# A change to a kernel

A Trainium2 kernel in raw Bass. Each change is traced through the code before it is run; then its result is given, and at the end why.

## The inputs

From the reference program:

~~~python
D_MODEL = 1024
BATCH = 1
SEQ = 256
DEPTH = 1
GRID_W = 64
CTX_LEN = 256
M_HEADS = 8
M_QK_DIM = 64
M_V_DIM = 128
M_QK = M_HEADS * M_QK_DIM
M_V = M_HEADS * M_V_DIM
M_CHUNK = 64
H_HEADS = 8
H_K_DIM = 128
H_V_DIM = 128
H_K = H_HEADS * H_K_DIM
H_V = H_HEADS * H_V_DIM
H_CHUNK = 16
FFN_HIDDEN = 2816
N_MOD = 9
EPS = 1e-6
PROJ_SIZES = (M_QK, M_QK, M_V, M_V, 2 * M_HEADS, 2 * M_HEADS,
              H_K, 2 * H_K, H_V, H_V, D_MODEL, D_MODEL)
DEPTH_2 = 2
D_FF = 2816
NSA_HEADS = 8
NSA_GROUPS = 2
NSA_HPG = NSA_HEADS // NSA_GROUPS
NSA_DH = 64
CMP_BLOCK = 32
CMP_STRIDE = 16
CMP_HIDDEN = 256
SEL_BLOCK = 64
SEL_TOPN = 16
WINDOW = 512
Q_BLOCK = 64
GLA_HEADS = 4
GLA_DK = 128
GLA_DV = 256
GLA_RANK = 16
GLA_TAU = 16.0
GLA_CHUNK = 64
REL_BUCKETS = 32
REL_MAX_DIST = 1024
NEG = -1e30
D_IN = sum(W_IN_SPLITS)
_drawn_inputs = setup_inputs
def setup_inputs(seed=0):
    out = dict(first_inputs(seed))
    for name, value in second_inputs(seed + 1).items():
        if name != "x":
            out[name + "_2"] = value
    return out
def setup_inputs(seed=0):
    import zlib
    import numpy as np
    out = dict(_drawn_inputs(seed))
    spreads = {}
    factors = {'mlstm_norm': 4.247,
     'hgrn_lb_logits': 5.844,
     'hgrn_norm': 2.743,
     'cmp_pos_k_2': 4.309,
     'gla_a_b_2': 2.905,
     'ffn2_norm': 3.015}
    for name, (base, spread) in spreads.items():
        noise = np.random.default_rng([zlib.crc32(name.encode()), seed]).standard_normal(out[name].shape)
        drawn = base * np.exp(spread * noise) if base else spread * noise
        out[name] = jnp.asarray(drawn.astype(out[name].dtype))
    for name, factor in factors.items():
        out[name] = (out[name] * factor).astype(out[name].dtype)
    return out
~~~

## The kernel

This version passes the check below. Parts that the changes do not touch are left out, as marked.

~~~python
import math
import numpy as np
import concourse.bass as bass
from concourse import mybir
from contextlib import ExitStack
F32 = mybir.dt.float32
F32R = mybir.dt.float32r
I32 = mybir.dt.int32
ALU = mybir.AluOpType
ACT = mybir.ActivationFunctionType
AX = mybir.AxisListType
P = 128
D = 1024
KD = D // P
S = 256
ST = S // P
F = 2816
FT = F // P
N = 512
CW = 4
FIRST = 16512
SLOTS = 4
EPS = 1e-6
MODS = (0, 1, 3, 4, 6, 7, 2, 5, 8)
def build(nc, t, out):
    ctx = ExitStack()
    with ctx:
        def sb(name, shape, dt=F32):
            return ctx.enter_context(nc.sbuf_tensor(name, shape, dt))
        def sem(name):
            return ctx.enter_context(nc.semaphore(name))
        ring = sb("ring", [P, SLOTS, CW, N])
        xT = sb("xT", [P, KD, 2 * S])
        ARENA = 26 * 1024
        arena = sb("arena", [P, ARENA])
        AT_XT = FIRST + 4 * SLOTS * CW * N
        AT_ARENA = AT_XT + 4 * KD * 2 * S
# ... lines 38 to 40 left out
        xT_r = parts("xT_parts", AT_XT, KD, 2 * S)
        X = sb("X", [P, 2 * ST, D])
        xn = sb("xn", [P, 2, D])
        ident = sb("ident", [P, P])
        cT = sb("cT", [P, KD, 2])
        scT = sb("scT", [P, KD, 2])
        gains = sb("gains", [P, 3, KD])
        pick = sb("pick", [2, 2, P])
# ... lines 49 to 58 stand in the diff
            size = int(np.prod(shape))
            assert at + size <= ARENA
            v = arena[0:parts, at:at + size]
            if len(shape) == 2:
                return v.rearrange("p (a b) -> p a b", b=shape[1])
            if len(shape) == 3:
                return v.rearrange("p (a b c) -> p a b c", b=shape[1], c=shape[2])
# ... lines 66 to 72 stand in the diff
        high = parts("ring_high", AT_ARENA + 4 * 17408, SLOTS, CW * N)
# ... lines 74 to 82 left out
        def x_low(nt, k, t_, parts=False):
            if nt == 4:
                return (xTl_r if parts else xTl)[:, k, t_ * P:(t_ + 1) * P]
            return (xT_r if parts else xT)[:, k, S + t_ * P:S + (t_ + 1) * P]
# ... lines 87 to 94 left out
        gmx = room(13344, ST, D)
# ... lines 96 to 101 stand in the diff
        kh = room(11264, 4, 2 * S)
# ... lines 103 to 128 left out
        gains2 = sb("gains2", [P, 6, KD])
# ... lines 130 to 159 left out
        pair = [ctx.enter_context(nc.psum_tensor(f"pair{i}", [P, 2, N], F32)) for i in range(4)]
        bank = [pair[i // 2][:, i % 2, :] for i in range(8)]
        acc, trb, misc = bank[0:4], bank[4:6], bank[6:8]
        loaded = [sem(f"chunk_loaded{i}") for i in range(SLOTS)]
        read = [sem(f"chunk_read{i}") for i in range(SLOTS)]
        high_ready = sem("high_parts")
# ... lines 166 to 171 left out
        g_read = sem("hidden_parts_read")
        dn_full = sem("down_products")
        up4_full = sem("wide_up_products")
        sil4_done = sem("wide_sil_done")
        prod4_done = sem("wide_hidden")
        gh4_done = sem("wide_hidden_high")
        gl4_done = sem("wide_hidden_low")
        g4_read = sem("wide_hidden_read")
# ... lines 180 to 183 left out
        evac = [sem(f"evacuated{i}") for i in range(4)]
        tr_full = sem("transposed")
        tr_out = sem("transposed_out")
        sc_done = sem("sc_done")
        bc_full = sem("gate_rows_broadcast")
# ... lines 189 to 198 stand in the diff
        rows_b = sem("gate_rows_log")
# ... lines 200 to 234 left out
        out_done = sem("out_done")
# ... lines 236 to 245 left out
        y_done = sem("merged")
        ones_set = sem("ones_set")
        dve_seq = sem("vector_step")
        act_seq = sem("scalar_step")
        NCH = t["stream"].shape[0]
        block = ctx.enter_context(nc.Block())
        class Count:
# ... lines 253 to 259 stand in the diff
        def down_bank(nt, t_, n):
            return bank[4 + t_ if n == 0 else t_] if nt == 4 else bank[4 + 2 * t_ + n]
        BLOCK = FT + FT // 2
        def ffn_order(nt):
# ... lines 264 to 266 left out
            for f in range(FT):
                order.append(("up", f))
# ... lines 269 to 274 stand in the diff
            return sum(low_on(n) == low_on(j) for n in range(j))
        BLOCK_LOWS = [sum(low_on(n) == e for n in range(BLOCK)) for e in range(2)]
        def up(v, i, per):
            return v if i is None else v + i * per
        @block.sync
        def _(sp):
            for j in range(SLOTS):
                sp.dma_start(ring[:, j], t["stream"][j]).then_inc(loaded[j], 16)
# ... lines 283 to 291 left out
        def _(pe):
# ... lines 293 to 308 left out
            def mm3(o, lh, ll, wl, wh, start, stop, inc=None):
                mm(o, lh, wl, start, False)
                mm(o, ll, wh, False, False)
                mm(o, lh, wh, False, stop, inc)
# ... lines 313 to 326 left out
            def modulation():
# ... lines 328 to 353 left out
                def spread(g):
                    n = c.acc + g
                    pe.wait_ge(evac[n % 4], n // 4 + 1)
                    for r in range(2 if g < 2 else 1):
                        if c.bc >= 2:
                            pe.wait_ge(bc_out, c.bc - 1)
# ... lines 360 to 364 left out
                    spread(g - 1)
# ... lines 366 to 389 stand in the diff
                settled()
                def weights(j, i, width):
                    slot = (c.chunk + j) % SLOTS
                    at = slice(i * width, (i + 1) * width)
                    return ring_r[:, slot].rearrange("p a b -> p (a b)")[:, at], high[:, slot, at]
                def up_tile(j, f):
# ... lines 396 to 406 stand in the diff
                            if nt == 4:
                                x = xT_r[:, k, 0:T]
# ... lines 409 to 414 left out
                            else:
                                mm(o[:, 0:T], wl, xT_r[:, k, 0:T], False, False)
                                mm(o[:, :], wh, xT_r[:, k, :], False, k == KD - 1, inc)
# ... lines 418 to 439 stand in the diff
                c.chunk += BLOCK
# ... lines 441 to 444 left out
            def down(nt, kt, src):
                for n in range(2):
                    for k in range(kt):
                        q = n * kt + k
                        ch = c.chunk + q // CW
# ... lines 450 to 465 left out
            def settled():
                for n in range(c.acc - 4, c.acc):
                    pe.wait_ge(evac[n % 4], n // 4 + 1)
            def dense_tokens(groups, tiles, src, width=N):
                for g in range(groups):
                    for n, t_ in enumerate(tiles):
                        group_tile(c.acc, c.chunk, n == 0, n == len(tiles) - 1,
                                   lambda k: src[:, k, t_ * P:(t_ + 1) * P], width)
                        c.acc += 1
                    c.chunk += 2
# ... lines 476 to 557 left out
            def branch_out(src):
# ... lines 559 to 561 left out
                dense_tokens(2, range(2), hT)
            def mix_out():
# ... lines 564 to 570 stand in the diff
                for l, B in enumerate(LEVELS):
# ... lines 572 to 666 left out
            def attention():
# ... lines 668 to 714 left out
                        turn(h - 1)
# ... lines 716 to 724 stand in the diff
                dense_features(0, S)
                bank_wait(c.acc)
                for k in range(KD):
                    if k % CW == 0:
                        chunk_wait(c.chunk + k // CW)
# ... lines 730 to 761 left out
                        c.acc += 1
# ... lines 763 to 785 stand in the diff
        @block.scalar
        def _(act):
            c = Count()
            def step(ins):
                c.seq += 1
                ins.then_inc(act_seq, 1)
                act.wait_ge(act_seq, c.seq)
# ... lines 793 to 803 left out
            def modulation():
# ... lines 805 to 807 left out
                for g in range(6):
                    for r in range(2 if g < 2 else 1):
                        act.wait_ge(bc_full, c.bc + 1)
                        slot = 3 if r else g // 2
                        act.activation(gateB[:, slot, (g % 2) * N:(g % 2 + 1) * N], misc[c.bc % 2][:, :], ACT.Copy,
# ... lines 813 to 843 stand in the diff
                        act.wait_ge(g4_read, f - 1)
                    act.activation(gh4[:, f % 2, :], gT[:, f, :], ACT.Copy).then_inc(gh4_done, 1)
                def gate_wide(f):
                    act.wait_ge(up4_full, f + 1)
                    if f >= 2:
                        act.wait_ge(prod4_done, f - 1)
                    act.activation(sil4[:, f % 2, :], pair[f % 2][:, 0, :], ACT.Silu).then_inc(sil4_done, 1)
                def cross_copy(f):
                    act.wait_ge(up_full, c.f + f + 1)
                    if f >= 2:
                        act.wait_ge(both_done, c.f + f - 1)
                    act.activation(cross[:, f % 2, :, :], pair[f % 2][:, :, S:2 * S], ACT.Copy).then_inc(cross_done, 1)
                def gate(f):
                    act.wait_ge(both_done, c.f + f + 1)
# ... lines 858 to 889 stand in the diff
                for j in range(4):
                    act.wait_ge(acc_full, c.acc + 1)
                    act.activation(km[:, j, :], acc[c.acc % 4][:, :], ACT.Identity,
                                   bias=bF[:, 4 + j:5 + j]).then_inc(evac[c.acc % 4], 1)
# ... lines 894 to 933 left out
            def hgrn():
# ... lines 935 to 940 left out
                for hg in range(2):
# ... lines 942 to 948 left out
                    for d in range(2):
# ... lines 950 to 970 left out
                        for j in range(4):
# ... lines 972 to 974 left out
                            else:
                                act.activation(E[:, 1, j, :], cum[:, j, 0, 0:S], ACT.Exp, scale=-1.0,
                                               bias=cum[:, j, 0, S:S + 1])
# ... lines 978 to 985 left out
                for n in (c.acc - 2, c.acc - 1):
                    act.wait_ge(evac[n % 4], n // 4 + 1)
                c.acc += 4
                head_norm(ACT.Silu, Hx, gx)
# ... lines 990 to 995 stand in the diff
            def head_norm(func, src, gate, heads=H):
                c.hn += 1
                act.activation(Pm[:, 0:2, :, :].rearrange("p a b c -> p (a b c)"),
                               src.rearrange("p a b -> p (a b)"), ACT.Square).then_inc(hn_sq, 1)
                act.wait_ge(hn_var, c.hn)
                act.activation(ssq[:, 0:2 * heads], ssq[:, 0:2 * heads], ACT.Sqrt).then_inc(hn_sd, 1)
                settled()
                act.activation(gate, gate, func).then_inc(hn_gate, 1)
            def attention():
                def exps(h):
                    act.wait_ge(ns_m, c.ns + h + 1)
                    L = Lb[:, h % 2, :]
                    for i, (lo, hi) in enumerate(SEGMENTS):
                        ins = act.activation(L[:, lo:hi], L[:, lo:hi], ACT.Exp, bias=mx[:, h % 2, i:i + 1],
                                             accum_out=sm[:, h % 2, i:i + 1])
# ... lines 1011 to 1017 left out
                def output(h):
# ... lines 1019 to 1021 left out
                    act.activation(oaT[f, j, :], misc[h % 2][f, 0:S], ACT.Copy).then_inc(ns_h, 1)
                for h in range(H + 3):
                    if h < H:
                        exps(h)
                    if 2 <= h < H + 2:
                        turned(h - 2)
                    if h >= 3:
# ... lines 1029 to 1039 stand in the diff
                act.dma_start(ab, t["ab"][l]).then_inc(layer_in, 16)
                act.dma_start(gainC, t["ggain"][l:l + 1].to_broadcast([P, D])).then_inc(layer_in, 16)
# ... lines 1042 to 1068 left out
                def take(dst, n, func=ACT.Copy):
                    act.wait_ge(acc_full, c.acc + 1)
                    g, t_ = divmod(n, 2)
                    act.activation(dst[:, t_, g * N:(g + 1) * N], acc[c.acc % 4][:, :],
                                   func).then_inc(evac[c.acc % 4], 1)
# ... lines 1074 to 1077 left out
                settled()
                head_norm(ACT.Silu, Hx, rx, 4)
# ... lines 1080 to 1103 stand in the diff
            def step(ins):
                c.seq += 1
                ins.then_inc(dve_seq, 1)
                dve.wait_ge(dve_seq, c.seq)
            def modulation():
# ... lines 1109 to 1136 left out
                dve.wait_ge(tr_out, c.tr)
                dve.wait_ge(more_consts, MORE_CONSTS)
                for u, (s, r) in enumerate(((0, 0), (0, 1), (1, 0), (1, 1), (2, 0))):
                    dve.scalar_tensor_tensor(out=normA[:, u, :], in0=modT[:, (2 * s + 1) * 8:(2 * s + 2) * 8, r],
# ... lines 1141 to 1183 stand in the diff
                    c.fstep += 1
                    ins.then_inc(f_step, 1)
                    dve.wait_ge(f_step, c.fstep)
                def low(j):
# ... lines 1188 to 1190 left out
                    dve.wait_ge(high_ready, c.high + j + 1)
# ... lines 1192 to 1234 left out
                c.high += BLOCK
                c.block += 1
# ... lines 1237 to 1248 stand in the diff
                    c.turn = 1 - c.turn
                    part = tmp[:, c.turn, :]
                    ins = dve.tensor_tensor(out=part, in0=src, in1=gateB[:, slot_of(t_), cols], op=ALU.mult)
                    if out_of is None:
                        step(ins)
                    else:
                        ins.then_inc(evac[out_of % 4], 1)
                        dve.wait_ge(evac[out_of % 4], out_of // 4 + 1)
                    dve.tensor_tensor(out=X[:, t_, cols], in0=X[:, t_, cols], in1=part,
                                      op=ALU.add).then_inc(resid, 1)
# ... lines 1259 to 1314 left out
                def weights(h):
                    for d in range(2):
                        dve.wait_ge(d_done, 2 * h + d + 1)
                        a = 2 * (h % 2)
                        Q = Pm[:, a + d, :, :]
                        lat = acc[a][:, :].rearrange("p (a b) -> p a b", b=S)
                        cx = acc[a + 1][:, :].rearrange("p (a b) -> p a b", b=S)
                        lo, hi = (0, S) if d == 0 else (0, P)
                        dve.tensor_tensor(out=Q[:, 0, lo:hi], in0=lat[:, 0, lo:hi], in1=Q[:, 0, lo:hi], op=ALU.mult)
                        lo, hi = (P, S) if d == 0 else (0, S)
                        dve.tensor_tensor(out=Q[:, 1, lo:hi], in0=lat[:, 1, lo:hi], in1=Q[:, 1, lo:hi], op=ALU.mult)
                        dve.tensor_tensor(out=Q[:, 2:4, :], in0=cx, in1=Q[:, 2:4, :], op=ALU.mult).then_inc(p_done, 1)
# ... lines 1327 to 1372 left out
            def collect_flips(dst, tiles, kt, grid=False):
                for t_ in tiles:
                    for u in range(kt // 4):
                        dve.wait_ge(tr_full, c.tr + 1)
                        src = trb[c.tr % 2][:, :].rearrange("p (a b) -> p a b", b=P)
                        if grid:
                            o = dst[:, 4 * u:4 * u + 4, :].rearrange("p a (r w) -> p a w r", r=4)
                            o = o[:, :, t_ * 32:(t_ + 1) * 32, :]
                            src = src.rearrange("p a (w r) -> p a w r", r=4)
                            for j in range(4):
                                ins = dve.tensor_copy(o[:, j], src[:, j])
                        else:
                            ins = dve.tensor_copy(dst[:, 4 * u:4 * u + 4, t_ * P:(t_ + 1) * P], src)
                        ins.then_inc(tr_out, 1)
                        c.tr += 1
# ... lines 1388 to 1516 left out
            def merge_second():
# ... lines 1518 to 1520 left out
                for g in range(2):
                    for t_ in range(2):
                        part = scratch[:, (2 * g + t_) * N:(2 * g + t_ + 1) * N]
                        cols = slice(g * N, (g + 1) * N)
                        evacuate(part, lambda o, b: dve.tensor_tensor(
                            out=o, in0=b[:, :], in1=ghx[:, t_, cols], op=ALU.mult))
                        n = c.acc - 1
# ... lines 1528 to 1534 stand in the diff
                        dve.wait_ge(acc_full, c.acc + 1)
                        update(t_, n, acc[c.acc % 4][:, :], c.acc)
# ... lines 1537 to 1541 left out
            def halved(t_, n, src, _):
                cols = slice(n * N, (n + 1) * N)
                dve.scalar_tensor_tensor(out=X[:, t_, cols], in0=src, scalar=0.5, in1=X[:, t_, cols],
                                         op0=ALU.mult, op1=ALU.add).then_inc(resid, 1)
            def plain(t_, n, src, a):
                cols = slice(n * N, (n + 1) * N)
                dve.tensor_tensor(out=X[:, t_, cols], in0=src, in1=X[:, t_, cols],
                                  op=ALU.add).then_inc(evac[a % 4], 1)
            def attention():
# ... lines 1551 to 1567 left out
                def scale(h):
                    dve.wait_ge(ns_e, c.ns + h + 1)
                    z, w, L = sm[:, h % 2, :], wt[:, h % 2, :], Lb[:, h % 2, :]
                    step(dve.tensor_scalar(z, z, 1e-30, None, ALU.max))
                    step(dve.reciprocal(z, z))
                    for kind, i in ((1, 0), (2, 2), (0, 4)):
                        ins = dve.tensor_tensor(out=w[:, i:i + 2], in0=z[:, i:i + 2], in1=ga[:, :, 3 * h + kind],
                                                op=ALU.mult)
                    step(ins)
                    for i, (lo, hi) in enumerate(SEGMENTS):
                        ins = dve.tensor_scalar(L[:, lo:hi], L[:, lo:hi], w[:, i:i + 1], None, ALU.mult)
                    ins.then_inc(ns_w, 1)
# ... lines 1580 to 1587 left out
                for h in range(H + 2):
# ... lines 1589 to 1592 left out
                    if 1 <= h <= H:
                        scale(h - 1)
# ... lines 1595 to 1603 stand in the diff
                for j in range(4):
# ... lines 1605 to 1607 left out
                for x in range(2):
                    dve.wait_ge(acc_full, c.acc + 1)
                    for g in range(2):
                        for half in range(2):
# ... lines 1612 to 1614 left out
                            ins = dve.tensor_tensor(out=o, in0=src.rearrange("p (c l) -> p l c", l=16),
# ... lines 1616 to 1673 left out
                for g in range(2):
                    for t_ in range(2):
                        part = scratch[:, (2 * g + t_) * N:(2 * g + t_ + 1) * N]
                        cols = slice(g * N, (g + 1) * N)
                        gate = gm2[:, t_, D + g * N:D + (g + 1) * N]
                        evacuate(part, lambda o, b: dve.tensor_tensor(out=o, in0=b[:, :], in1=gate, op=ALU.mult))
                        n = c.acc - 1
# ... lines 1681 to 1705 stand in the diff
            merge_first()
# ... lines 1707 to 1713 stand in the diff
            layer(0)
            layer(1)
            dve.wait_ge(final_in, 32)
            block_norm(xn, gainC, out_done)
        @block.gpsimd
        def _(gp):
            c = Count()
            def low(j):
                slot = (block_chunk[c.block] + j) % SLOTS
                gp.wait_ge(high_ready, c.high + j + 1)
                w = ring[:, slot].rearrange("p a b -> p (a b)")
                gp.tensor_tensor(out=ring_r[:, slot].rearrange("p a b -> p (a b)"), in0=w, in1=high[:, slot, :],
                                 op=ALU.subtract).then_inc(low_ready[0], 1)
            def ffn(nt):
                for j in range(BLOCK):
                    if not low_on(j):
                        low(j)
                c.high += BLOCK
                c.block += 1
# ... lines 1733 to 1748 left out
            gp.wait_ge(bias_out, H)
            gp.dma_start(t["scratch"], rep_rows).then_inc(bias_done, 16)
            gp.wait_ge(bias_done, 16)
            gp.dma_start(TB, bass.AP(t["scratch"].tensor, P - 1, [[H * RW - 1, P], [RW, H], [1, S]])).then_inc(
                bias_done, 16)
            for _ in range(2):
                ffn(2)
# ... lines 1756 to 1765 stand in the diff
MASK_FLOOR = -1e25
# ... lines 1767 to 1783 left out
    for cols in col_lists:
# ... lines 1785 to 1792 left out
    tiles = []
# ... lines 1794 to 1798 left out
        up = [np.concatenate([w_in[:, f * P:(f + 1) * P], w_in[:, F + f * P:F + (f + 1) * P]], 1)
              .reshape(KD, P, 2 * P).transpose(1, 0, 2).reshape(P, CW, N) for f in range(FT)]
# ... lines 1801 to 1810 left out
        for of, i in order:
# ... lines 1812 to 1831 left out
        def ffn(a, b, c_):
            add_ffn(np.concatenate([v[a][l], v[b][l]], 1), v[c_][l], 2)
# ... lines 1834 to 1892 left out
~~~

## The check

Each version is built for the chip and then run in the instruction-level simulator with its race detector on. The run must end, and the outputs must be finite and agree with the reference within bounds. A version can fail by a data race, a semaphore race, a deadlock, NaN or inf, wrong values, a read of memory that it has not written, or a refusal by the build. The simulator fills memory that was never written with NaN and refuses most reads of bytes that still belong to an earlier tile.

## Change 1, to the kernel above

~~~diff
--- before.py
+++ after.py
@@ -49,10 +49,12 @@
         modT = sb("modT", [P, 48, 2])
         normA = sb("normA", [P, 5, KD])
         gateB = sb("gateB", [P, 4, D])
-        ss = sb("ss", [P, 4])
+        ss = sb("ss", [P, 2, 4])
         var = sb("var", [P, 4])
         sd = sb("sd", [P, 4])
+        spare = sb("spare", [P, 1])
         rstd = sb("rstd", [P, 4])
+        diag = sb("diag", [P, 4, P])
         tmp = sb("tmp", [P, 2, N])
         modrow = sb("modrow", [2, 2, N])
         def room(at, *shape, parts=P):
@@ -66,7 +68,7 @@
             return v
         gT = room(0, FT, 2 * S)
         adab = room(0, 18 * N, parts=2)
-        junk = room(FT * 2 * S, D)
+        junk = room(FT * 2 * S, 4, N)
         sil4 = room(FT * 2 * S + D, 2, N)
         xTl = room(13312, KD, 2 * S)
         xTl_r = parts("xT_low_parts", AT_ARENA + 4 * 13312, KD, 2 * S)
@@ -96,6 +98,7 @@
         Hm = room(15392, ST, D)
         Pm = room(17440, 4, 4, S)
         hT = room(21536, KD, S)
+        yT = room(15360, KD, S)
         vi = room(4096, 4, D)
         ghx = room(8192, ST, D)
         qh = room(10240, 4, S)
@@ -189,10 +192,13 @@
         bc_out = sem("gate_rows_out")
         mod_done = sem("mod_done")
         resid = sem("residual_updated")
-        squares = sem("squares_summed")
-        var_done = sem("var_done")
+        squares = sem("squares_of_half_summed")
+        var_done = sem("first_half_squares_kept")
         sd_done = sem("sd_done")
-        xn_done = sem("xn_done")
+        rstd_done = sem("rstd_on_diagonal")
+        x_turned = sem("normalized_turned")
+        x_whole = sem("normalized_whole")
+        x_split = sem("normalized_split")
         stored = sem("stored")
         bias_in = sem("mix_biases_loaded")
         rows_a = sem("gate_rows_ready")
@@ -253,7 +259,7 @@
             def __init__(self):
                 self.low, self.high, self.block = [0, 0], 0, 0
                 self.f = self.fstep = self.dn = self.full = self.turn = 0
-                self.chunk = self.acc = self.tr = self.bc = self.resid = self.norm = self.xn = self.seq = 0
+                self.chunk = self.acc = self.tr = self.bc = self.resid = self.squares = self.sd = self.rstd = self.turned = self.split = self.seq = 0
                 self.hn = self.y = self.d = self.e = self.g = self.a = self.p = 0
                 self.lf = self.ns = self.layer = self.at = 0
         block_chunk = []
@@ -269,6 +275,8 @@
                 if f % 2 == 0 and 2 <= f <= FT - 4:
                     order.append(("down", f // 2 - 1))
             return order + [("down", FT // 2 - 2), ("down", FT // 2 - 1)]
+        def norm_bank(nt, t_, h):
+            return bank[4 * h + t_] if nt == 4 else bank[4 + 2 * t_ + h]
         def low_on(j):
             return 0 if j < 3 or j % 2 == 0 else 1
         def lows_before(j):
@@ -366,24 +374,24 @@
                 spread(5)
                 c.acc += 6
                 c.chunk += 12
-            def norm(tiles, for_ffn=False):
-                for pair_ in range(len(tiles) // 2):
-                    for h in range(2):
-                        for t_ in range(2):
-                            if h == 0:
-                                pe.wait_ge(xn_done, c.xn + t_ + 1)
-                            pe.wait_ge(tr_out, c.tr - 1) if c.tr >= 2 else None
-                            for j in range(4):
-                                m = pe.transpose(trb[c.tr % 2][:, j * P:(j + 1) * P],
-                                                 xn[:, (c.xn + t_) % 2, (4 * h + j) * P:(4 * h + j + 1) * P],
-                                                 ident[:, :])
-                                if owed and j == 0:
-                                    m.then_inc(owed.pop(), 1)
-                            m.then_inc(tr_full, 1)
-                            c.tr += 1
-                    c.xn += 2
-                if not for_ffn:
-                    pe.wait_ge(tr_out, c.tr)
+            def norm(nt, for_ffn=False):
+                for h in range(2):
+                    for t_ in range(nt):
+                        if h == 0:
+                            pe.wait_ge(rstd_done, c.rstd + t_ + 1)
+                        for j in range(4):
+                            k = 4 * h + j
+                            m = pe.matmul(norm_bank(nt, t_, h)[:, j * P:(j + 1) * P], X[:, t_, k * P:(k + 1) * P],
+                                          diag[:, t_, :], start=True, stop=True)
+                            if owed and j == 0:
+                                m.then_inc(owed.pop(), 1)
+                        m.then_inc(x_turned, 1)
+                c.rstd += nt
+                c.turned += 2 * nt
+                if for_ffn:
+                    c.split += 2 * nt
+                else:
+                    pe.wait_ge(x_whole, c.turned)
             def ffn(nt):
                 block_chunk.append(c.chunk)
                 T = nt * P
@@ -396,11 +404,12 @@
                     low_wait(j)
                     if f >= 2:
                         pe.wait_ge(prod4_done if nt == 4 else both_done, c.f + f - 1)
-                    for half in range(2):
+                    for q in range(4):
+                        part, half = divmod(q, 2) if f == 0 else divmod(q, 2)[::-1]
+                        if f == 0 and half == 0:
+                            pe.wait_ge(x_split, c.split - (0 if part else nt))
                         o = pair[f % 2][:, half, :]
-                        for k in range(KD):
-                            if j == 0 and half == 0 and k % 4 == 0:
-                                pe.wait_ge(tr_out, c.tr - (0 if k else 2))
+                        for k in range(4 * part, 4 * part + 4):
                             wl, wh = weights(j, 2 * k + half, P)
                             last = half == 1 and k == KD - 1
                             inc = (up4_full if nt == 4 else up_full) if last else None
@@ -418,22 +427,23 @@
                     owed.append(read[(c.chunk + j) % SLOTS])
                 def down_tile(j, i):
                     low_wait(j)
-                    for f in (2 * i, 2 * i + 1):
+                    fs = (2 * i, 2 * i + 1)
+                    for f in fs:
                         pe.wait_ge(gl4_done if nt == 4 else g_done, c.f + f + 1)
+                    passes = [(f, t_, n) for f in fs for n in range(2) for t_ in range(nt)] if i < FT // 2 - 1 else \
+                             [(f, t_, n) for n in range(2) for f in fs for t_ in range(nt)]
+                    for f, t_, n in passes:
                         gh, gl = (gh4[:, f % 2, :], gl4[:, f % 2, :]) if nt == 4 else (gh2[:, f % 4, :], gl2[:, f % 4, :])
-                        tiles = [(t_, n) for n in range(2) for t_ in range(nt)] if nt == 4 else \
-                                [(t_, n) for t_ in range(nt) for n in range(2)]
-                        for t_, n in tiles:
-                            if nt == 4 and f == 0 and n == 1 and t_ == 0:
-                                pe.wait_ge(prod4_done, c.f + FT)
-                            wl, wh = weights(j, 2 * (f % 2) + n, N)
-                            ts_ = slice(t_ * P, (t_ + 1) * P)
-                            inc = None
-                            if f == FT - 1:
-                                inc = dn_full
-                            elif (t_, n) == tiles[-1]:
-                                inc = g4_read if nt == 4 else g_read
-                            mm3(down_bank(nt, t_, n), gh[:, ts_], gl[:, ts_], wl, wh, f == 0, f == FT - 1, inc)
+                        if nt == 4 and f == 0 and n == 1 and t_ == 0:
+                            pe.wait_ge(prod4_done, c.f + FT)
+                        wl, wh = weights(j, 2 * (f % 2) + n, N)
+                        ts_ = slice(t_ * P, (t_ + 1) * P)
+                        inc = None
+                        if f == FT - 1:
+                            inc = dn_full
+                        elif n == 1 and t_ == nt - 1:
+                            inc = g4_read if nt == 4 else g_read
+                        mm3(down_bank(nt, t_, n), gh[:, ts_], gl[:, ts_], wl, wh, f == 0, f == FT - 1, inc)
                     owed.append(read[(c.chunk + j) % SLOTS])
                 for j, (what, i) in enumerate(ffn_order(nt)):
                     (up_tile if what == "up" else down_tile)(j, i)
@@ -564,7 +574,7 @@
                 c.y += 4
                 pe.wait_ge(y_done, c.y)
                 flips(y, range(2), KD)
-                dense_tokens(2, range(2), hT)
+                dense_tokens(2, range(2), yT)
             def pairs(l):
                 return (trb, misc)[l % 2]
             def levels(d, between=None):
@@ -716,9 +726,9 @@
                 c.ns += H
                 pe.wait_ge(ns_h, c.ns)
             def layer():
-                norm(range(2), for_ffn=True)
+                norm(2, True)
                 ffn(2)
-                norm(range(2))
+                norm(2)
                 if not c.layer:
                     bias_toeplitz()
                 dense_features(0, S)
@@ -763,23 +773,23 @@
                 dense_tokens(2, range(2), xT)
                 branch_out(Hx)
                 mix_out2()
-                norm(range(2), for_ffn=True)
+                norm(2, True)
                 ffn(2)
             def mix_out2():
                 c.y += 4
                 pe.wait_ge(y_done, c.y)
                 flips(y2, range(2), KD)
-                dense_tokens(2, range(2), hT)
+                dense_tokens(2, range(2), yT)
             modulation()
-            norm(range(4), for_ffn=True)
+            norm(4, True)
             ffn(4)
-            norm(range(4))
+            norm(4)
             mlstm()
             branch_out(Hm)
             hgrn()
             branch_out(Hx)
             mix_out()
-            norm(range(2), for_ffn=True)
+            norm(2, True)
             ffn(2)
             layer()
             layer()
@@ -813,31 +823,46 @@
                                        scale=1.0 if slot == 1 else 0.5).then_inc(bc_out, 1)
                         c.bc += 1
                 c.acc += 6
-            def norm(tiles):
-                if c.resid:
-                    act.wait_ge(resid, c.resid)
-                if c.layer:
-                    settled()
-                for n, t_ in enumerate(tiles):
+            def sqrt_table():
+                act.activation(spare[:, :], ident[:, 0:1], ACT.Sqrt)
+            def norm(nt, source, a_of=None, b_of=None, split=0):
+                for q in range(2 * nt):
+                    n, t_ = divmod(q, nt)
+                    if source == "residual":
+                        act.wait_ge(resid, c.resid - 2 * nt + q + 1)
+                    elif source == "products":
+                        m = c.acc - 4 + q
+                        act.wait_ge(evac[m % 4], m // 4 + 1)
+                    c.squares += 1
+                    if q >= 4:
+                        act.wait_ge(squares, c.squares - 4)
+                    act.activation(junk[:, q % 4, :], X[:, t_, n * N:(n + 1) * N], ACT.Square, scale=D ** -0.5,
+                                   accum_out=ss[:, n, t_:t_ + 1]).then_inc(squares, 1)
                     if n:
-                        act.wait_ge(act_seq, c.seq)
-                    ins = act.activation(junk, X[:, t_, :], ACT.Square, accum_out=ss[:, n:n + 1])
-                    if n < len(tiles) - 1:
-                        c.seq += 1
-                        ins.then_inc(act_seq, 1)
-                ins.then_inc(squares, 1)
-                c.norm += 1
-                act.wait_ge(var_done, c.norm)
-                act.activation(sd[:, 0:len(tiles)], var[:, 0:len(tiles)], ACT.Sqrt).then_inc(sd_done, 1)
-            def ffn(nt):
-                first = block_chunk[c.block]
-                def split(j):
-                    if j >= BLOCK:
-                        return
-                    ch = first + j
-                    act.wait_ge(loaded[ch % SLOTS], 16 * (ch // SLOTS + 1))
-                    act.activation(high[:, ch % SLOTS, :],
-                                   ring[:, ch % SLOTS].rearrange("p a b -> p (a b)"), ACT.Copy).then_inc(high_ready, 1)
+                        c.sd += 1
+                        act.wait_ge(var_done, c.sd)
+                        act.wait_ge(squares, c.squares)
+                        act.activation(sd[:, t_:t_ + 1], ss[:, 1, t_:t_ + 1], ACT.Sqrt,
+                                       bias=var[:, t_:t_ + 1]).then_inc(sd_done, 1)
+                if a_of is None:
+                    return
+                for q in range(2 * nt):
+                    h, t_ = divmod(q, nt)
+                    c.turned += 1
+                    act.wait_ge(x_turned, c.turned)
+                    a, b = a_of(t_), b_of(t_)
+                    for j in range(4):
+                        k = 4 * h + j
+                        ins = act.activation(x_low(split, k, t_) if split else xT[:, k, t_ * P:(t_ + 1) * P],
+                                             norm_bank(nt, t_, h)[:, j * P:(j + 1) * P], ACT.Identity,
+                                             bias=0.0 if b is None else b[:, k:k + 1], scale=a[:, k:k + 1])
+                    ins.then_inc(x_whole, 1)
+            def split(b, j):
+                ch = block_chunk[b] + j
+                act.wait_ge(loaded[ch % SLOTS], 16 * (ch // SLOTS + 1))
+                act.activation(high[:, ch % SLOTS, :],
+                               ring[:, ch % SLOTS].rearrange("p a b -> p (a b)"), ACT.Copy).then_inc(high_ready, 1)
+            def ffn(nt, then_ffn=False):
                 def hidden_high(f):
                     act.wait_ge(prod4_done, f + 1)
                     if f >= 2:
@@ -858,32 +883,43 @@
                     if f >= 2:
                         act.wait_ge(g_done, c.f + f - 1)
                     act.activation(sil2[:, f % 2, :], both[:, f % 2, 0, :], ACT.Silu).then_inc(sil_done, 1)
-                for j in range(3):
-                    split(j)
+                def ahead(j):
+                    if j + 3 < BLOCK:
+                        split(c.block, j + 3)
+                    elif then_ffn and j + 3 < BLOCK + 2:
+                        split(c.block + 1, j + 3 - BLOCK)
+                split(c.block, 2)
                 for j, (what, i) in enumerate(ffn_order(nt)):
                     if nt == 4 and what == "up":
                         gate_wide(i)
-                        split(j + 3)
+                        ahead(j)
                         if i >= FT - 2:
                             hidden_high(i - FT + 2)
+                        if i == FT - 1:
+                            sqrt_table()
                     elif nt == 4:
                         if 2 * i + 2 < FT:
                             hidden_high(2 * i + 2)
-                        split(j + 3)
+                        ahead(j)
                         if 2 * i + 3 < FT:
                             hidden_high(2 * i + 3)
+                    elif what == "up" and i < FT - 1:
+                        cross_copy(i)
+                        ahead(j)
+                        gate(i)
                     elif what == "up":
                         cross_copy(i)
-                        split(j + 3)
                         gate(i)
+                        sqrt_table()
+                        ahead(j)
                     else:
-                        split(j + 3)
+                        ahead(j)
                 if nt == 2:
                     c.f += FT
                 c.block += 1
                 c.resid += 2 * nt
             def mlstm():
-                act.wait_ge(tr_out, 12 + 8 + 8)
+                act.wait_ge(squares, c.squares)
                 act.dma_start(biasB, t["bT"][0:1, 0:3 * D].to_broadcast([P, 3 * D])).then_inc(bias_in, 16)
                 act.dma_start(gainB, t["mgain"].to_broadcast([P, D])).then_inc(bias_in, 16)
                 c.acc += 4
@@ -990,6 +1026,11 @@
                 act.activation(ghx, ghx, ACT.Sigmoid).then_inc(merge_gate, 1)
                 c.acc += 4 + 4
                 c.resid += 4
+                c.y += 4
+                sqrt_table()
+                act.wait_ge(y_done, c.y)
+                split(c.block, 0)
+                split(c.block, 1)
             def settled():
                 for n in range(c.acc - 4, c.acc):
                     act.wait_ge(evac[n % 4], n // 4 + 1)
@@ -1029,11 +1070,10 @@
                         output(h - 3)
                 c.ns += H
             def layer(l):
-                norm(range(2))
+                norm(2, "residual", lambda t_: gains2[:, 3 * l, :], lambda t_: None, 2)
                 c.layer += 1
                 ffn(2)
-                norm(range(2))
-                act.wait_ge(squares, c.norm)
+                norm(2, "residual", lambda t_: gains2[:, 3 * l + 1, :], lambda t_: None)
                 act.dma_start(pos, t["pos"][l]).then_inc(layer_in, 16)
                 act.dma_start(w2c, t["w2c"][l]).then_inc(layer_in, 16)
                 act.dma_start(wa2, t["wa2"][l]).then_inc(layer_in, 16)
@@ -1080,24 +1120,31 @@
                 for n in range(4):
                     take(gm2[:, :, D:2 * D], n, ACT.Sigmoid)
                 c.acc += 4 + 4
-                c.tr += 8
-                norm(range(2))
-                ffn(2)
+                c.y += 4
+                sqrt_table()
+                act.wait_ge(y_done, c.y)
+                split(c.block, 0)
+                split(c.block, 1)
+                norm(2, "products", lambda t_: gains2[:, 3 * l + 2, :], lambda t_: None, 2)
+                ffn(2, l == 0)
             modulation()
             act.wait_ge(more_consts, MORE_CONSTS)
             lower_bounds()
-            norm(range(4))
+            sqrt_table()
+            split(0, 0)
+            split(0, 1)
+            norm(4, "inputs", lambda t_: normA[:, t_ // 2, :], lambda t_: modT[:, 0:8, t_ // 2], 4)
             ffn(4)
-            norm(range(4))
+            norm(4, "residual", lambda t_: normA[:, 2 + t_ // 2, :], lambda t_: modT[:, 16:24, t_ // 2])
             mlstm()
             hgrn()
-            norm(range(2))
-            ffn(2)
-            norm(range(2))
-            c.resid += 2
+            norm(2, "residual", lambda t_: normA[:, 4, :], lambda t_: modT[:, 32:40, 0], 2)
+            ffn(2, True)
+            norm(2, "residual")
+            c.resid += 4
             layer(0)
             layer(1)
-            norm(range(2))
+            norm(2, "residual")
         @block.vector
         def _(dve):
             c = Count()
@@ -1141,43 +1188,30 @@
                                              scalar=1.0, in1=gains[:, s, :], op0=ALU.add,
                                              op1=ALU.mult).then_inc(mod_done, 1)
                 dve.wait_ge(mod_done, 5)
-            def norm(tiles, a_of, b_of, split=0):
-                c.norm += 1
-                m = len(tiles)
-                dve.wait_ge(squares, c.norm)
-                dve.tensor_scalar(var[:, 0:m], ss[:, 0:m], 1.0 / D, EPS, ALU.mult, ALU.add).then_inc(var_done, 1)
-                dve.wait_ge(sd_done, c.norm)
-                step(dve.reciprocal(rstd[:, 0:m], sd[:, 0:m]))
-                def scale(n):
-                    if n >= 2:
-                        dve.wait_ge(tr_full, c.tr + 4 * (n // 2 - 1) + 3 + n % 2)
-                    dve.tensor_scalar(xn[:, (c.xn + n) % 2, :], X[:, tiles[n], :], rstd[:, n:n + 1], None,
-                                      ALU.mult).then_inc(xn_done, 1)
-                scale(0)
-                scale(1)
-                for tr in range(c.tr, c.tr + 2 * m):
-                    pair_, h, second = (tr - c.tr) // 4, (tr - c.tr) // 2 % 2, (tr - c.tr) % 2
-                    t_ = tiles[2 * pair_ + second]
-                    dve.wait_ge(tr_full, tr + 1)
+            def rstds(nt):
+                for t_ in range(nt):
+                    dve.wait_ge(squares, c.squares + t_ + 1)
+                    dve.tensor_scalar(var[:, t_:t_ + 1], ss[:, 0, t_:t_ + 1], EPS, None,
+                                      ALU.add).then_inc(var_done, 1)
+                c.squares += 2 * nt
+                for t_ in range(nt):
+                    c.sd += 1
+                    dve.wait_ge(sd_done, c.sd)
+                    step(dve.reciprocal(rstd[:, t_:t_ + 1], sd[:, t_:t_ + 1]))
+                    yield t_
+            def norm(nt, split=0):
+                for t_ in rstds(nt):
+                    dve.tensor_scalar(diag[:, t_, :], ident[:, :], rstd[:, t_:t_ + 1], None,
+                                      ALU.mult).then_inc(rstd_done, 1)
+                for q in range(2 * nt if split else 0):
+                    h, t_ = divmod(q, nt)
                     ks = slice(4 * h, 4 * h + 4)
-                    for j in range(4):
-                        k = 4 * h + j
-                        a, b = a_of(t_), b_of(t_)
-                        ins = dve.tensor_scalar(x_low(split, k, t_) if split else xT[:, k, t_ * P:(t_ + 1) * P],
-                                                trb[tr % 2][:, j * P:(j + 1) * P],
-                                                a[:, k:k + 1], None if b is None else b[:, k:k + 1], ALU.mult,
-                                                *([] if b is None else [ALU.add]))
-                    if split:
-                        step(ins)
-                        high_, whole = xT_r[:, ks, t_ * P:(t_ + 1) * P], x_low(split, ks, t_)
-                        step(dve.tensor_copy(high_, whole))
-                        ins = dve.tensor_tensor(out=x_low(split, ks, t_, True), in0=whole, in1=high_,
-                                                op=ALU.subtract)
-                    ins.then_inc(tr_out, 1)
-                    if h == 1 and 2 * pair_ + 2 < m:
-                        scale(2 * pair_ + 2 + second)
-                c.tr += 2 * m
-                c.xn += m
+                    dve.wait_ge(x_whole, c.turned + q + 1)
+                    high_, whole = xT_r[:, ks, t_ * P:(t_ + 1) * P], x_low(split, ks, t_)
+                    step(dve.tensor_copy(high_, whole))
+                    dve.tensor_tensor(out=x_low(split, ks, t_, True), in0=whole, in1=high_,
+                                      op=ALU.subtract).then_inc(x_split, 1)
+                c.turned += 2 * nt
             def ffn(nt, update):
                 first = block_chunk[c.block]
                 def fstep(ins):
@@ -1237,12 +1271,11 @@
                 if nt == 2:
                     c.f += FT
                     c.dn += FT - 1
-                tiles = [(t_, n) for n in range(2) for t_ in range(nt)] if nt == 4 else \
-                        [(t_, n) for t_ in range(nt) for n in range(2)]
-                for t_, n in tiles:
-                    c.full = c.full + 1
-                    dve.wait_ge(dn_full, c.full)
-                    update(t_, n, down_bank(nt, t_, n), None)
+                for n in range(2):
+                    for t_ in range(nt):
+                        c.full = c.full + 1
+                        dve.wait_ge(dn_full, c.full)
+                        update(t_, n, down_bank(nt, t_, n), None)
             def gated(slot_of):
                 def update(t_, n, src, out_of):
                     cols = slice(n * N, (n + 1) * N)
@@ -1528,7 +1561,7 @@
                         dve.wait_ge(evac[n % 4], n // 4 + 1)
                         dve.tensor_tensor(out=y[:, t_, cols], in0=y[:, t_, cols], in1=part,
                                           op=ALU.add).then_inc(y_done, 1)
-                collect_flips(hT, range(2), KD)
+                collect_flips(yT, range(2), KD)
             def residual(update):
                 for n in range(2):
                     for t_ in range(2):
@@ -1595,9 +1628,9 @@
                 c.ns += H
             def layer(l):
                 c.layer += 1
-                norm(range(2), lambda t_: gains2[:, 3 * l, :], lambda t_: None, 2)
+                norm(2, 2)
                 ffn(2, halved)
-                norm(range(2), lambda t_: gains2[:, 3 * l + 1, :], lambda t_: None)
+                norm(2)
                 if l == 0:
                     bias_toeplitz()
                 dve.wait_ge(layer_in, LAYER * c.layer)
@@ -1681,25 +1714,24 @@
                         dve.wait_ge(evac[n % 4], n // 4 + 1)
                         dve.tensor_tensor(out=y2[:, t_, cols], in0=y2[:, t_, cols], in1=part,
                                           op=ALU.add).then_inc(y_done, 1)
-                collect_flips(hT, range(2), KD)
+                collect_flips(yT, range(2), KD)
                 residual(plain)
-                norm(range(2), lambda t_: gains2[:, 3 * l + 2, :], lambda t_: None, 2)
+                norm(2, 2)
                 ffn(2, halved)
             def block_norm(dst, gain, done):
-                c.norm += 1
-                dve.wait_ge(squares, c.norm)
-                dve.tensor_scalar(var[:, 0:2], ss[:, 0:2], 1.0 / D, EPS, ALU.mult, ALU.add).then_inc(var_done, 1)
-                dve.wait_ge(sd_done, c.norm)
-                step(dve.reciprocal(rstd[:, 0:2], sd[:, 0:2]))
-                for t_ in range(2):
-                    dve.scalar_tensor_tensor(out=dst[:, t_, :], in0=X[:, t_, :], scalar=rstd[:, t_:t_ + 1],
-                                             in1=gain, op0=ALU.mult, op1=ALU.mult).then_inc(done, 1)
+                for t_ in rstds(2):
+                    pass
+                for n in range(2):
+                    for t_ in range(2):
+                        cols = slice(n * N, (n + 1) * N)
+                        dve.scalar_tensor_tensor(out=dst[:, t_, cols], in0=X[:, t_, cols], scalar=rstd[:, t_:t_ + 1],
+                                                 in1=gain[:, cols], op0=ALU.mult, op1=ALU.mult).then_inc(done, 1)
             modulation()
             dve.wait_ge(bc_out, 8)
             lower_bounds()
-            norm(range(4), lambda t_: normA[:, t_ // 2, :], lambda t_: modT[:, 0:8, t_ // 2], 4)
+            norm(4, 4)
             ffn(4, gated(lambda t_: 0 if t_ < 2 else 3))
-            norm(range(4), lambda t_: normA[:, 2 + t_ // 2, :], lambda t_: modT[:, 16:24, t_ // 2])
+            norm(4)
             dve.memset(ones[:, :], 1.0).then_inc(ones_set, 1)
             dve.wait_ge(ones_set, 1)
             mlstm()
@@ -1707,7 +1739,7 @@
             hgrn()
             merge_second()
             residual(gated(lambda t_: 1))
-            norm(range(2), lambda t_: normA[:, 4, :], lambda t_: modT[:, 32:40, 0], 2)
+            norm(2, 2)
             ffn(2, gated(lambda t_: 2))
             dve.wait_ge(final_in, 16)
             block_norm(X, gateB[:, 1, :], resid)
@@ -1756,10 +1788,12 @@
             gp.wait_ge(hn_out, 4)
             gp.dma_start(gainC, t["fgain"][1:2].to_broadcast([P, D])).then_inc(final_in, 16)
             ffn(2)
-            for t_ in range(2):
-                gp.wait_ge(out_done, t_ + 1)
-                gp.dma_start(out[0, t_ * P:(t_ + 1) * P, :], xn[:, t_, :]).then_inc(stored, 16)
-            gp.wait_ge(stored, 32)
+            for n in range(2):
+                for t_ in range(2):
+                    cols = slice(n * N, (n + 1) * N)
+                    gp.wait_ge(out_done, 2 * n + t_ + 1)
+                    gp.dma_start(out[0, t_ * P:(t_ + 1) * P, cols], xn[:, t_, cols]).then_inc(stored, 16)
+            gp.wait_ge(stored, 64)
 FIRST_CONSTS = 16 * 4
 MORE_CONSTS = 16 * 7
 LAYER = 16 * 5
~~~

### Trace

1. The hunks, in order.
 - Buffers: `ss` becomes [P,2,4]. `spare` and `diag` are new. `junk` grows to 4 x N at arena 11264. `yT` is added at 15360.
 - Semaphores: `rstd_done`, `x_turned`, `x_whole` and `x_split` replace `xn_done`. New counters and `norm_bank` are added.
 - PE: `norm` becomes matmuls of X with `diag`. `up_tile` visits the k halves in another order. `down_tile` puts n outermost in its last tile. The mix reads `yT`.
 - ACT: it squares halves, adds the halves under Sqrt, evacuates the turned tiles, splits two weight chunks early and calls `sqrt_table`.
 - DVE: `rstds`, `diag`, the split parts, n-outer updates and `block_norm` by halves.
 - Pool: four output DMAs, and a wait for 64.

2. Arena.
 - `junk` covers 11264..13312, and `sil4` 12288..13312, so `junk[2:4]` lies on `sil4`. Can a square hit a live `sil4`? In the norm after `ffn(4)` even q=0 waits for `resid` 1, which follows every hidden product on DVE, so `sil4` is dead. Before `ffn(4)`, the last `act.wait_ge(squares, c.squares)` covers all eight squares before any Silu.
 - `xTl` starts at 13312, just past `junk`.
 - `yT` covers 15360..17408 and ends where `high` starts (17408). It shares 32 columns with `gmx` (13344..15392) and most of `Hm`. Both feed the first branch, which is merged before `hgrn`. The places of `y`, `y2`, `gm2` and the two-tile hidden buffers are in left-out lines.

3. Squares and rstd, nt=4, from zero.
 - ACT q=0..3 writes `ss[:,0,0..3]`, `squares` 1..4. DVE waits for `c.squares + t_ + 1` = 1..4, writes `var`, `var_done` 1..4. q=4 waits for `squares` 1, reuses `junk[0]`, then waits for `var_done` 1 and `squares` 5, and takes Sqrt(ss1 + var).
 - The scale `D ** -0.5` squared is 1/1024, so `sd` is sqrt(mean + EPS).
 - A cycle? DVE issues all four `var` before waiting for `sd_done`, so none.
 - `c.squares += 2 * nt` gives 8 on both sides. The next ACT write of `ss[:,0]` follows its wait for `var_done`.

4. Turning.
 - PE waits for `rstd_done`, then computes X_slice.T @ diag: out[feature, token] = X[token, feature] * rstd[token], which is what the transpose of `xn` held. Both operands are fp32 in SBUF and each output is 128 columns of one bank.
 - Every region has its own start and stop, so clearing written-bits over the bank harms no other finished region; by the Trainium skill's PSUM page only bits are cleared, not data.
 - nt=4 uses banks 0..3 for h=0 and 4..7 for h=1. nt=2 uses 4, 6, 5, 7. Old readers: DVE waited for `bc_out` 8 and `tr_out` before its first rstd. In later norms every down bank was read by an update before `rstds`.
 - ACT reads each bank after its own `x_turned`, and PE does not return to that bank within the norm.
 - `normA` and `modT`, now read by ACT, were finished at `dve.wait_ge(mod_done, 5)`, which precedes `rstd_done`, hence `x_turned`.

5. Split parts and first up tile.
 - DVE waits for `x_whole` at `c.turned + q + 1`, copies the high part with `step`, subtracts, and increments `x_split`.
 - For nt=4, PE's `c.split` is 8. Part 0 waits for 4, part 1 for 8. Q order for f=0 is (part, half) = (0,0), (0,1), (1,0), (1,1). For f>0 it is half-major. In both the last pass has half 1 and k=7, so the increment stays last.
 - The two halves accumulate in different banks, so interleaving them clears nothing open. Banks 0 and 1 were read before `x_split` 4.
 - For nt=2, up tiles use banks 0..3 while the norm used 4..7.
 - Non-split norms add 2*nt to `turned` on all three engines. PE waits for `x_whole` there.

6. Last down tile.
 - i=10 has f=20 and 21. Order: n=0 (20, 21), then n=1 (20, 21). `dn_full` comes at f=21 in n-outer, t-inner order, and DVE's loop has the same order.
 - `down_bank` for n=0 is 4 and 6 with nt=2, while PE writes 5 and 7. For nt=4 it is 4..7 against 0..3. No bank is shared.
 - Read counts remain 21 per block: f=20 still signals once, at n=1. `hidden_high(20)` needs 19 reads, from f=18 in the tile before.

7. `resid` values.
 - ffn(4) gives 8, the mix 12, ffn(2) 16. `block_norm` now adds 4 for 20, matched by `c.resid += 4`. Layer 0's first norm waits for 17..20 in n, t order. Its first ffn gives 24 and its second 28.
 - `"products"` uses m = c.acc-4+q. `plain` increments `evac` on the X write itself, in the same n, t order.

8. Early splits: can high parts get out of order?
 - `split(0,0)` and `split(0,1)`, then 2, then j+3 up to 32. `hgrn` issues 0, 1 of block 1. `ffn(2, True)` issues 33 and 34 at j=30 and 31, which are 0, 1 of the next block. Layer 0's first ffn has none, and its pair comes after `y_done`. `ffn(2, l == 0)` serves layer 1. Each pair appears once, so `high_ready` stays sequential.

9. Could an early split deadlock?
 - Chunk first+0 loads after chunk first-4 is read, the mix's first. PE gets there through `y_done` and DVE flips, neither needing anything that ACT issues after its own wait for `y_done`. First+1 needs first-3, released when the second group starts, whose banks DVE empties.
 - In the chained case chunk 33 needs chunk 29, released by tile 30's first matmul; ACT did `cross_copy(21)` and `gate(21)` first. Chunk 34 needs chunk 30, released in tile 31, fed by DVE.
 - Chunk first+3 needs a release attached to a norm matmul. ACT asks for it after the norm, so it is met.
 - The early high part may lie on `hT` or `Pm`. At `y_done` their PE readers are finished, and `yT` ends at 17408.

10. Left-over waits.
 - `mlstm` dropped its wait for `tr_out` 28, whose count would no longer be reached. The `x_turned` waits before it already show all of `ffn(4)` finished. Other absolute `tr_out` waits, if any, are left out.
 - `spare` is written from `ident`, loaded before PE used it in modulation, and never read. Successive writes have waits for later ACT work between them.

11. Space, per partition.
 - Ring 32768, xT 16384, arena 106496, X 16384, xn 8192, gateB 16384, tmp and modrow 8192: 204800. The small printed ones with `diag` add about 4.6 KB. From 16512 this reaches about 225.9 KB against 229376. Left-out tensors must fit in roughly 3.4 KB, so the total cannot be formed.

12. End: `out_done` gets 4 increments in n, t order, Pool waits for 1..4, and four DMAs give 64.

13. Every printed count closes. The riskiest new access is the early high-part write beside the mix's read of `yT`, closed by `yT` ending at 17408 and by `act.wait_ge(y_done, c.y)`. Residual doubt lies in the unseen placements and the space total. The forecast is a pass.

Verdict before the run: it passes the check (chance of passing: 73 in 100).

### Result

The version passed the check. It also gave the right result on a Trainium2 chip.

## Why change 1 passed

A near version was refused by the build:

~~~text
AssertionError: tensor_scalar on nc.gpsimd: op0=add and op1=pow must each be one of bypass, add, subtract, mult, max, min, is_equal, is_gt, is_ge, is_le, is_lt, the Pool engine's TENSOR_SCALAR op set (neuron-cc: NCC_IXCG966 "Instruction engine check failed (Pool)"; a bit-vector op pair is a Vector-engine-only form there, NCC_IBIR766). not_equal and the bit-vector ops run on nc.vector.tensor_scalar; divide, pow, mod and abs_max on neither engine's tensor_scalar
  line 1906, in kernel: build(nc, t, out)
  line 1731, in build: @block.gpsimd
  line 1734, in _: gp.tensor_scalar(rstd[:, 0:1], var[:, 0:1], 1.0, -0.5, ALU.add, ALU.pow)
~~~

From that version to this one (the hunks that bear on the fault; 9 others are left out):

~~~diff
--- before.py
+++ after.py
@@ -833,4 +839,10 @@
                     act.activation(junk[:, q % 4, :], X[:, t_, n * N:(n + 1) * N], ACT.Square, scale=D ** -0.5,
                                    accum_out=ss[:, n, t_:t_ + 1]).then_inc(squares, 1)
+                    if n:
+                        c.sd += 1
+                        act.wait_ge(var_done, c.sd)
+                        act.wait_ge(squares, c.squares)
+                        act.activation(sd[:, t_:t_ + 1], ss[:, 1, t_:t_ + 1], ACT.Sqrt,
+                                       bias=var[:, t_:t_ + 1]).then_inc(sd_done, 1)
                 if a_of is None:
                     return
@@ -1174,11 +1192,12 @@
                 for t_ in range(nt):
                     dve.wait_ge(squares, c.squares + t_ + 1)
-                    step(dve.tensor_scalar(var[:, t_:t_ + 1], ss[:, 0, t_:t_ + 1], EPS, None, ALU.add))
+                    dve.tensor_scalar(var[:, t_:t_ + 1], ss[:, 0, t_:t_ + 1], EPS, None,
+                                      ALU.add).then_inc(var_done, 1)
+                c.squares += 2 * nt
                 for t_ in range(nt):
-                    dve.wait_ge(squares, c.squares + nt + t_ + 1)
-                    step(dve.tensor_tensor(out=var[:, t_:t_ + 1], in0=var[:, t_:t_ + 1], in1=ss[:, 1, t_:t_ + 1], op=ALU.add))
-                    step(dve.tensor_scalar(rstd[:, t_:t_ + 1], var[:, t_:t_ + 1], -0.5, None, ALU.divide))
+                    c.sd += 1
+                    dve.wait_ge(sd_done, c.sd)
+                    step(dve.reciprocal(rstd[:, t_:t_ + 1], sd[:, t_:t_ + 1]))
                     yield t_
-                c.squares += 2 * nt
             def norm(nt, split=0):
                 for t_ in rstds(nt):
@@ -1732,5 +1751,4 @@
         def _(gp):
             c = Count()
-            gp.tensor_scalar(rstd[:, 0:1], var[:, 0:1], 1.0, -0.5, ALU.add, ALU.pow)
             def low(j):
                 slot = (block_chunk[c.block] + j) % SLOTS
~~~

The easiest place to break is how the reciprocal root gets computed. The near version stopped at build on the Pool line `gp.tensor_scalar(rstd[:, 0:1], var[:, 0:1], 1.0, -0.5, ALU.add, ALU.pow)`. The message gives the rule: `pow` is outside Pool's tensor_scalar op set, and `divide` and `pow` run on neither engine's tensor_scalar. The Vector line with `ALU.divide` by -0.5 in its `rstds` raised nothing before that, although the body under `@block.vector` stands before the one under `@block.gpsimd`; by the message it is no valid form either, but no refusal of it is shown. It is also no square root.

The passing version has neither line. ScalarE takes `ACT.Sqrt` of `ss[:, 1, t_:t_ + 1]` with `bias=var[:, t_:t_ + 1]`, and VectorE does `step(dve.reciprocal(rstd[:, t_:t_ + 1], sd[:, t_:t_ + 1]))`. The Trainium skill's ScalarE page advises the same two instructions in place of Rsqrt, but names the reciprocal first and the Sqrt second; here the root comes first, which gives the same quantity. The only `tensor_scalar` left in `rstds` is `ALU.add` with EPS, which is not among the ops that the message rules out.

The split over two engines is ordered. `then_inc(var_done, 1)` meets `act.wait_ge(var_done, c.sd)`, and `act.wait_ge(squares, c.squares)` covers the accumulated second half. `then_inc(sd_done, 1)` meets `dve.wait_ge(sd_done, c.sd)`. DVE issues all first-half adds before its first `sd_done` wait, so no cycle forms. The scale `D ** -0.5` squared gives 1/1024, so the value is the mean plus EPS.

The trace in hindsight. The forecast was right. Step 3 decided it: `squares` 1 to 4, `var_done` 1 to 4, then Sqrt at q=4, with the mean and EPS correct. Step 13 ranks the early high-part write as riskiest and nowhere asks whether each arithmetic op is legal for its engine, which is where the near version fell. Step 4 explains old readers of banks 4 to 7 by down updates, but the norms after a mix follow other users of `trb` and `misc`; that case was not traced. Steps 2, 9 and 10 rest partly on left-out lines for `gmx` and `Hm` readers, chunk releases and other `tr_out` waits. Step 11 could not form the total: about 3.4 KB remained for unseen tensors. The pass settles that it fits, and that the simulator found no race or deadlock.

To carry over. When a change reworks a reciprocal square root, check each ALU op against the set the builder allows for that engine's tensor_scalar, then check that every hand-over between ScalarE and VectorE is covered by an increment and wait, its own or a chain of them through another engine.
